# A change to a kernel

A Trainium2 kernel in Tile. Each change is traced through the code before it is run; then its result is given, and at the end why.

## The inputs

From the reference program:

~~~python
D_MODEL = 1024
BATCH = 1
SEQ = 1024
DEPTH = 1
DEC_BATCH = 1
DEC_SEQ = 32
PAST_LEN = 256
CHUNK = 64
GLA_H = 6
GLA_DK = 32
GLA_DV = 64
GLA_RANK = 16
GLA_GATE_NORM = 16.0
HG_H = 5
HG_DK = 64
HG_DV = 64
ML_H = 5
ML_DK = 64
ML_DV = 64
ML_CONV = 4
D_MIX = GLA_H * GLA_DV + HG_H * HG_DV + ML_H * ML_DV
D_FF = 2816
FFN_CONV = 3
EPS = 1e-6
NEG_BIG = -1e30
SPLIT_SIZES = (GLA_H * GLA_DK, GLA_H * GLA_DK, GLA_H * GLA_DV, GLA_RANK, GLA_H * GLA_DV,
               HG_H * HG_DK, HG_H * HG_DK, HG_H * HG_DV, HG_H * HG_DV,
               ML_H * ML_DK, ML_H * ML_DK, ML_H * ML_DV, ML_H, ML_H, ML_H * ML_DV)
N_IN = sum(SPLIT_SIZES)
kernel_name = 'hybrid_gla_hgrn2_mlstm_stream_step'
_drawn_inputs = setup_inputs
def setup_inputs(seed: int = 0) -> dict:
    key = jax.random.key(seed)
    ks = jax.random.split(key, 32)
    def nrm(k, shape, s):
        return s * jax.random.normal(k, shape, jnp.float32)
    def gain(k, shape):
        return 1.0 + 0.05 * jax.random.normal(k, shape, jnp.float32)
    D = D_MODEL
    return {
        'x_prompt': nrm(ks[0], (BATCH, SEQ, D), 1.0),
        'x_sample': nrm(ks[1], (DEC_BATCH, DEC_SEQ, D), 1.0),
        'state_gla': nrm(ks[2], (DEPTH, DEC_BATCH, GLA_H, GLA_DK, GLA_DV), 0.5),
        'state_hgrn': nrm(ks[3], (DEPTH, DEC_BATCH, HG_H, HG_DK, HG_DV), 1.0),
        'state_mlstm_C': nrm(ks[4], (DEPTH, DEC_BATCH, ML_H, ML_DK, ML_DV), 0.1),
        'state_mlstm_n': nrm(ks[5], (DEPTH, DEC_BATCH, ML_H, ML_DK), 0.1),
        'state_mlstm_m': nrm(ks[6], (DEPTH, DEC_BATCH, ML_H), 1.0),
        'cache_mlstm_conv': nrm(ks[7], (DEPTH, DEC_BATCH, ML_CONV - 1, 2 * ML_H * ML_DK), 1.0),
        'cache_ffn_conv': nrm(ks[8], (DEPTH, DEC_BATCH, FFN_CONV - 1, 2 * D_FF), 1.0),
        'g_mix_pre': gain(ks[9], (DEPTH, D)),
        'g_mix_post': gain(ks[10], (DEPTH, D)),
        'g_ffn_pre': gain(ks[11], (DEPTH, D)),
        'g_ffn_post': gain(ks[12], (DEPTH, D)),
        'w_in': nrm(ks[13], (DEPTH, D, N_IN), D ** -0.5),
        'gla_w_gate': nrm(ks[14], (DEPTH, GLA_RANK, GLA_H * GLA_DK), GLA_RANK ** -0.5),
        'gla_b_gate': nrm(ks[15], (DEPTH, GLA_H * GLA_DK), 0.1),
        'hgrn_lb': nrm(ks[16], (DEPTH, HG_H * HG_DK), 0.1),
        'ml_conv_w': nrm(ks[17], (DEPTH, ML_CONV, 2 * ML_H * ML_DK), ML_CONV ** -0.5),
        'ml_conv_b': nrm(ks[18], (DEPTH, 2 * ML_H * ML_DK), 0.01),
        'ml_b_i': nrm(ks[19], (DEPTH, ML_H), 0.1),
        'ml_b_f': jnp.linspace(3.0, 6.0, ML_H, dtype=jnp.float32)[None, :] + nrm(ks[20], (DEPTH, ML_H), 0.1),
        'g_head': gain(ks[21], (DEPTH, D_MIX)),
        'w_out': nrm(ks[22], (DEPTH, D_MIX, D), D_MIX ** -0.5),
        'ffn_w_up': nrm(ks[23], (DEPTH, D, 2 * D_FF), D ** -0.5),
        'ffn_conv_w': nrm(ks[24], (DEPTH, FFN_CONV, 2 * D_FF), FFN_CONV ** -0.5),
        'ffn_conv_b': nrm(ks[25], (DEPTH, 2 * D_FF), 0.01),
        'ffn_w_down': nrm(ks[26], (DEPTH, D_FF, D), D_FF ** -0.5),
    }
def setup_inputs(seed=0):
    import zlib
    import numpy as np
    out = dict(_drawn_inputs(seed))
    spreads = {}
    factors = {'ml_conv_b': 2.765, 'ffn_conv_b': 6.807}
    for name, (base, spread) in spreads.items():
        noise = np.random.default_rng([zlib.crc32(name.encode()), seed]).standard_normal(out[name].shape)
        drawn = base * np.exp(spread * noise) if base else spread * noise
        out[name] = __import__('jax').numpy.asarray(drawn.astype(out[name].dtype))
    for name, factor in factors.items():
        out[name] = (out[name] * factor).astype(out[name].dtype)
    return out
~~~

## The kernel

This version passes the check below. Parts that the changes do not touch are left out, as marked.

~~~python
import heapq
from contextlib import ExitStack
import numpy as np
import concourse.bass as bass
import concourse.tile as tile
from concourse import mybir
from concourse._compat import with_exitstack
F32 = mybir.dt.float32
F32R = mybir.dt.float32r
BF16 = mybir.dt.bfloat16
I32 = mybir.dt.int32
AF = mybir.ActivationFunctionType
ALU = mybir.AluOpType
PSUM = bass.MemoryType.PSUM
# ... lines 15 to 53 left out
def body(ctx: ExitStack, tc: tile.TileContext, a: dict):
# ... lines 55 to 62 left out
    def split(hi, lo, src, eng=None, heng=None):
        if heng is None:
# ... lines 65 to 67 left out
        (eng or pool).tensor_tensor(lo, src, hi.bitcast(F32), op=ALU.subtract)
# ... lines 69 to 108 left out
    def const(name, shape, dt=F32, src=None):
        t = cp.tile(shape, dt, name=name)
        if src is not None:
# ... lines 112 to 191 left out
    HSET = (2, 0, 4, 5)
# ... lines 193 to 221 left out
    def scale_x(g):
        for (u, off, n) in units_of(g):
            x = x_in.pop(u, None)
            x = load_x(u) if x is None else x
# ... lines 226 to 248 left out
    def weights(src, pool_, name, shape, tags=("wr", "wh", "wl"), bufs=(3, 4), eng=None, raw=None, heng=None,
                low=None, kept=False):
        r = raw
        if r is None:
# ... lines 253 to 256 left out
        if kept:
            sp.dma_start(l.bitcast(F32), low.bitcast(F32))
            if heng is None:
# ... lines 260 to 263 left out
        split(h, l, r, eng, heng)
        if low is not None:
            sp.dma_start(low.bitcast(F32), l.bitcast(F32))
        return h, l, r
    def out_units(g, dst, dst_s, rng, src, smp_off=None, rows=slice(0, 128), drows=None):
        t0, pl, sl = GROUPS[g]
        u0, nu = t0 // 128, pl // 128
        drows = rows if drows is None else drows
        sp.dma_start(dst[(slice(u0, u0 + nu), drows) + rng].rearrange("u p n -> p u n"),
                     src[rows, :pl].rearrange("p (u n) -> p u n", n=128))
        if sl:
            so = pl if smp_off is None else smp_off
            sp.dma_start(dst_s[(drows,) + rng], src[rows, so:so + sl])
    def inproj(g, xh, xl, normed, scaled=None):
# ... lines 278 to 282 left out
        def feat(t):
            wh, wl, _ = weights(a["w_feat"][t if t < 9 else t - 1], pa, f"wf{g}_{t}", [128, 8, 128],
                             eng=dve, heng=dve if t in HSET else None, raw=wraw.pop(t, None),
# ... lines 286 to 290 left out
        def conv(j, ps):
# ... lines 292 to 301 left out
            L = W - 3
# ... lines 303 to 310 left out
            ins = dve.scalar_tensor_tensor(o, th[:, :L], 1.0, y, op0=ALU.add, op1=ALU.mult)
# ... lines 312 to 316 left out
            return ins
        def vg_weights(blk):
# ... lines 319 to 321 left out
            for i, (src, ks, low) in enumerate(parts):
                wh, wl, _ = weights(src, pa, f"wt{g}_{blk}_{i}", [128, len(ks), 256 if blk else 282],
                                    raw=wraw.pop((blk, i), None), eng=dve, low=low, kept=g > 0)
# ... lines 325 to 410 left out
        def decays(f, ins):
# ... lines 412 to 426 left out
        def store_k(f, k, rows=slice(0, 128)):
            out_units(g, qkb_d, qkbs_d, (1, SLOT[f], slice(None)), k, None, rows)
# ... lines 429 to 436 left out
        def rows():
# ... lines 438 to 512 left out
        row = rows()
# ... lines 514 to 525 left out
        for t, f in ((4, 1), (5, 2)):
            ps = feat(t)
            q = t1("q", 2)
            ins = silu_q(q, ps, 0)
            store_q(f, q)
            decays(f - 1, ins)
# ... lines 532 to 535 left out
        ins = silu_q(q, ps1, 64)
        store_q(3, q)
        decays(2, ins)
        next(row, None)
        yield
        for t, j in ((10, 0), (11, 1), (12, 2), (13, 3)):
            ins = conv(j, feat(t))
            if j == 0:
                decays(3, ins)
# ... lines 545 to 565 left out
    def mixer(u, g, ci0):
# ... lines 567 to 651 left out
        def mm(ps, lh, rh, start=True, stop=True):
            return lambda: pe.matmul(ps, lh, rh, start=start, stop=stop, skip_group_check=True)
        ups = [mm(up[ch][r:r + 32, f, :], kt[o:o + m, 128 * f + r:128 * f + r + 32], v[o:o + m, 64 * p:64 * p + 64])
               for p, (f, r0, dk) in reversed(list(enumerate(PLANES)))
               for r in range(r0, r0 + dk, 32) for ch, (o, m) in enumerate(chunks)]
        inner = [mm(sms[h % 2][o:o + m, h // 2, :m], mk[64 * (h % 2):64 * (h % 2) + 64, h // 2, o:o + m],
# ... lines 658 to 685 left out
        def level(li, c, sc, lv):
# ... lines 687 to 693 left out
            if c > 1:
                L = Ld[li % 4][:, :, :n]
# ... lines 696 to 702 left out
            else:
                L = k4
# ... lines 705 to 713 left out
            for j in range(4):
                for (o, m) in chunks:
                    for hf in range(2):
                        f, q0, q1, p0 = HALVES[hf][j]
                        r = slice(64 * hf, 64 * hf + 64)
                        res.append(mm(sc[o:o + m, p0:p0 + (q1 - q0 + 1) // 2, 32 * lv:32 * lv + m // 2], L[r, f, o:o + m],
# ... lines 720 to 743 left out
        inner = [mm(ums[ch][64 * (h % 2):64 * (h % 2) + 64, h // 2, :], kw[o:o + m, min(h, 4), :], vmt[o:o + m, min(h, 4), :])
# ... lines 745 to 777 left out
        inner = [mm(ois[h % 2][o:o + m, h // 2, :], mq[64 * (h % 2):64 * (h % 2) + 64, h // 2, o:o + m],
                    Cs[ch][64 * (h % 2):64 * (h % 2) + 64, h // 2, :]) for h in range(5) for ch, (o, m) in enumerate(chunks)]
        inner += [mm(om[o:o + m, h, :], w[o:o + m, h * cl:h * cl + m], vmt[o:o + m, h, :])
# ... lines 781 to 809 left out
        inter = [mm(ots[p][0][o:o + m, ots[p][1], :], qbn[rows_of(p), n * QP[p % 6] + o:n * QP[p % 6] + o + m],
# ... lines 811 to 830 left out
        intra = [mm(ots[p][0][o:o + m, ots[p][1], :], P[o:o + m, p, :m], v[o:o + m, 64 * p:64 * p + 64],
# ... lines 832 to 961 left out
    def col_operands(pool_, q, s, between=lambda: None):
# ... lines 963 to 983 left out
        ins = halves("T4", t4)
# ... lines 985 to 1127 left out
    def down_all(ph, p6, gp):
# ... lines 1129 to 1163 left out
        count = [0]
        def raw(name):
            t, b = places[count[0] % 7]
            count[0] += 1
# ... lines 1168 to 1210 left out
        def rows(us):
            return slice(fcol(us[0]), fcol(us[0]) + 384)
        ASRC = dict(p1=lambda k: h_d[2 * k, :, rows(UPPER)], p2=lambda k: h_d[2 * k + 1, :, rows(UPPER)],
                    p4=lambda k: h_d[2 * k + 1, :, rows(LOWER)], p5=lambda k: s_d[k, :, 0], p6=lambda k: s_d[k, :, 3],
# ... lines 1215 to 1305 left out
        side.append(mixers(g))
    p1s.close()
    p2s = ExitStack()
    p2 = p2s.enter_context(tc.tile_pool(name="p2", bufs=1, side="right"))
    wo = [], [], out_weights(p2)
    p3s = ExitStack()
    x0 = p3s.enter_context(tc.tile_pool(name="p3", bufs=1, side="right")).tile([128, 8, 2, SUBS[0][1]], F32, name="xg0")
    xlate[0] = x0
    n0, n1 = SUBS[0][1], SUBS[1][1]
    smp = DEC // 2
    pool.memset(x0[:, :, 1, smp:smp + 2], 0.0)
    firsts = [outproj(p2, wo, u) for u in RING]
    merge(pipeline(firsts), 27, 3 * NMIX + 2)
    pump(1000)
    last = [outproj(p2, wo, u) for u in (6, 7)]
    for x in (last[0], last[0], last[1]):
        next(x)
    sp.dma_start(x0[:, :, 0, :], xn_d[:, :, 0:n0])
    sp.dma_start(x0[:, :, 1, :smp], xn_d[:, :, HW:HW + smp])
    sp.dma_start(x0[:, :, 1, smp + 2:smp + 130], xn_d[:, :, fcol(4):fcol(5)])
    pws.close()
    mxs.close()
    p4s, p5s, p6s, p7s, p8s, p9s = (ExitStack() for _ in range(6))
    p0 = p4s.enter_context(tc.tile_pool(name="p4r", bufs=1, side="left"))
    p4 = p4s.enter_context(tc.tile_pool(name="p4", bufs=1, side="left"))
    pxs = ExitStack()
    px = [pxs.enter_context(tc.tile_pool(name=f"px0{i}", bufs=1, side="left")) for i in range(2)]
    psf = p4s.enter_context(tc.tile_pool(name="psf", bufs=1, space=PSUM))
    praw += [p0, p4]
    upper.append(psf)
    raw0 = up_raw(0)
    pt = p5s.enter_context(tc.tile_pool(name="p5", bufs=1, side="left"))
    tail.append(lambda name: pt.tile([128, 1024], F32, tag="tail", name=name, bufs=3))
    jks.append(lambda name: pt.tile([128, 512], BF16, name=name))
    next(firsts[-1])
    next(last[0])
    next(last[1])
    ops = up_operands(0, raw0)
    W0 = next(ops)
    X = [col_operands(px, {f"B{k + 1}{j + 1}": x0[:, 4 * k:4 * k + 4, j, :] for k in range(2) for j in range(2)}, 0,
                      lambda: next(ops))]
    p3s.close()
    tp = p6s.enter_context(tc.tile_pool(name="p6", bufs=1, side="left"))
    x1 = tp.tile([128, 8, 2, n1], F32, name="xg1")
    xlate[1] = x1
    sp.dma_start(x1[:, :, 0, :GAP_S - n0], xn_d[:, :, n0:GAP_S])
    sp.dma_start(x1[:, :, 0, SMP - n0:], xn_d[:, :, SMP:HW])
    pool.memset(x1[:, :, 0, GAP_S - n0:SMP - n0], 0.0)
    for x in last:
        next(x)
    p2s.close()
    pas.close()
    pw_ = p7s.enter_context(tc.tile_pool(name="p7", bufs=1, side="right"))
    fhalo = pw_.tile([128, 44, 2], F32, name="fhalo")
    fconv = pw_.tile([128, 44, 4], F32, name="fconv_sb")
    sp.dma_start(fconv, a["fconv"])
    fcache = pw_.tile([128, 44, 2], F32, name="fcache_sb")
    sp.dma_start(fcache, a["fcache"])
    uus = [[pw_.tile([128, 2 + NCOL], F32, name=f"uu{j}") for j in range(2)]]
    for u in uus[0]:
        pool.memset(u[:, 0:2], 0.0)
    px1 = p8s.enter_context(tc.tile_pool(name="px1", bufs=1, side="right"))
    py = []
    X.append(None)
    for i, _ in enumerate(up_all(pw_, W0, X, uus, lambda: py[0])):
        if i < 2:
            next(last[i])
        if i == 1:
            X[1] = col_operands([px1] * 2, {f"B{k + 1}{j + 1}": x1[:, 4 * k:4 * k + 4, j, :] for k in range(2) for j in range(2)}, 1)
            p6s.close()
            p5s.close()
            py.append(p9s.enter_context(tc.tile_pool(name="p9", bufs=1, side="right")))
    pxs.close()
    p10 = pxs.enter_context(tc.tile_pool(name="p10", bufs=1, side="left"))
    gp = p10.tile([128, 1024], F32, name="gp")
    down_all(py[0], p10, gp)
    sp.dma_start(a["p_fc"], fhalo)
    sp.dma_start(a["q_fc"], fcache)
    p9s.close()
    p8s.close()
# ... lines 1386 to 1392 stand in the diff
ENGINES = ("PE", "DVE", "Activation", "Pool", "SP")
WINDOW = 3413.3
PRODUCT = {512: 227.5, 384: 175., 288: 132.5, 282: 131., 274: 127., 256: 119.5}
PACKET = ((4, 9), (32, 9), (128, 13), (256, 18), (512, 27), (1024, 46), (1536, 65), (2048, 84), (4096, 159), (8192, 330), (1 << 16, 2640))
TABLES = {"Ln": 5, "Gelu_apprx_tanh": 11, "Exp": 0, "Tanh": 0, "Square": 0}
def _aps(xs):
    return [a for a in xs if hasattr(a, "bass_ap")]
def _size(a):
    return int(np.prod([x[1] for x in a.ap[1:]]))
def _in_psum(a):
    return bass.MemoryType.PSUM in str(getattr(a.bass_ap.tensor, "space", ""))
def _in_dram(t):
    return bass.MemoryType.DRAM in str(getattr(t, "space", bass.MemoryType.DRAM))
def _region(t, a):
    ap, off = [tuple(x) for x in a.ap], a.bass_ap.offset
    if _in_dram(t):
        runs = [x for x in ap if x[1] > 1]
        last = runs.pop()[1] if runs and runs[-1][0] == 1 else 1
        o = np.array([off], np.int64)
        for s, c in runs:
            o = (o[:, None] + np.arange(c)[None] * s).ravel()
        lo, hi = o // 64, (o + last - 1) // 64
        w = int((hi - lo).max()) + 1
        ix = np.minimum(lo[:, None] + np.arange(w)[None], hi[:, None]).ravel()
        p0, p1 = 0, 128
    else:
        p0, o0 = divmod(off, int(np.prod(t.shape[1:])))
        p1 = p0 + ap[0][1]
        ix = np.array([o0], np.int64)
        for s, c in ap[1:]:
            if c > 1:
                ix = (ix[:, None] + np.arange(c)[None] * s).ravel()
    b = np.zeros(int(ix.max()) // 8 + 1, np.uint8)
    np.bitwise_or.at(b, ix >> 3, (1 << (ix & 7)).astype(np.uint8))
    return p0, p1, int.from_bytes(b.tobytes(), "little")
def _cost(i, e):
    ins, op = _aps(i.ins), i.opcode
    n = max((_size(a) for a in ins + _aps(i.outs)), default=1)
    ps = any(_in_psum(a) for a in ins + _aps(i.outs))
    src = [a for a in ins if _size(a) > 1 and not _in_psum(a)]
    scal = sum(1 for a in ins if _size(a) == 1) if n > 1 else 0
    if e == "DVE":
        single = not ps and len(src) < 2
        lock = 1 if len(src) > 1 or (not ps and op in ("TensorCopy", "TensorScalarPtr")) else 0
        if op == "TensorScalarPtr" and i.is_tensor_tensor_scan:
            d, lock = 142 + 2.11 * n, 1
        elif op == "CopyPredicated":
            s, c = i.outs[0].ap[-1]
            inner = c if s == 1 else 1
            d = 385 if n <= 100 else 950 if n > 400 else 940 if inner <= 2 and n > 300 else 530 if n > 300 or inner <= 2 else 326
        elif op == "Reciprocal":
            d = 45 + 29 * n
        elif op == "Memset":
            d = 58 + .834 * n
        elif single and op in ("TensorCopy", "TensorScalarPtr"):
            d = 156 + .514 * n + 62 * scal
        elif op == "TensorScalarPtr":
            d = (165 if ps else 150) + 1.04 * n + 65 * scal
        else:
            d = (148 if ps else 155) + 1.04 * n
        return d, max(d - 82, 20), lock
    if e == "Activation":
        d = (155 if ps else 192 if op == "TensorCopy" else 200) + .838 * n + 92 * (0 if op == "TensorCopy" else scal)
        return d, d + (60 if len(i.outs) > 1 else -98), 0
    if e == "Pool":
        if op == "TensorTensor":
            d = (550 if n == 1 else 320 + 169 * n) if str(i.op).endswith("pow") else \
                194 if n == 1 else (108 if str(i.op).endswith("subtract") else 179) + 2.2 * n
        else:
            d = 99 + .835 * n if op == "Memset" else 190
        return d, max(d - 65, 20), 1 if src else 2 if ins else 0
    if e == "SP":
        def run(a):
            r = 1
            for s, c in reversed([tuple(x) for x in a.ap][0 if _in_dram(a.bass_ap.tensor) else 1:]):
                if c > 1:
                    if s != r:
                        break
                    r *= c
            return r
        el, tot = min(run(i.outs[0]), run(i.ins[0])), int(np.prod([x[1] for x in i.outs[0].ap]))
# ... lines 1474 to 1476 left out
def _product(i):
    n, mode = _size(i.outs[0]), tuple(i.tile_size)
    f32, tr = str(i.ins[0].dtype).endswith("float32"), bool(i.is_transpose)
    r, c = i.tile_position
    cells = [x * 4 + y for x in range(r // 32, (r + mode[0]) // 32) for y in range(c // 32, (c + mode[1]) // 32)]
    t, off = i.outs[0].bass_ap.tensor, i.outs[0].bass_ap.offset
    bank = (t.name, off % int(np.prod(t.shape[1:])) // 512)
    sums = [(bank, x) for x in range(c // 32, (c + mode[1]) // 32)]
    if mode == (128, 128) or (mode == (128, 32) and not f32) or mode == (32, 128):
        g = PRODUCT.get(n, n / 2.4 + 12) if not f32 else max(n * 2 / 2.4 + 2.5, 60) if tr else 2 * max(n * 2 / 2.4 + 8, 112)
        return g, True, (128, 128) if mode == (128, 32) else mode, cells, (r, sums)
    return (2 if tr else 4) * n / 2.4 + (5 if tr else 10), False, mode, cells, (r, sums)
class Graph:
    def __init__(self, nc, tc):
        trace = nc.cur_bb.bb.instructions
        self.ins, self.eng, self.pred, self.cost, self.mm, self.table, self.pool = [], [], [], [], [], [], []
        self.tags = tags = {f"{k}_{p.name}_{p.id}": (p, m) for p in tc.info.pools for k, m in p.tag_meta.items()}
        regions, acc, inst = {}, {}, {}
        head, heads, order = {}, {}, {}
        for i in trace:
# ... lines 1497 to 1500 left out
            for a, wr in [(a, 0) for a in _aps(i.ins)] + [(a, 1) for a in _aps(i.outs)]:
# ... lines 1502 to 1504 left out
                if t.name not in acc:
                    acc[t.name], inst[t.name] = [], set()
                    order.setdefault(t.tag, []).append(t.name)
                    head[t.name], heads[t.tag] = heads.get(t.tag), n
# ... lines 1509 to 1516 left out
                for q, w, a0, a1, m2 in reversed(acc[t.name]):
                    pe = (e == "PE") + (self.eng[q] == "PE")
# ... lines 1519 to 1525 left out
        self.real = len(self.ins)
        users, tiles, joins = {}, {}, {}
        def follow(key, nodes, name):
            if key not in joins:
                joins[key] = self.node(None, None, dict.fromkeys(nodes, 1))
            for q, wr, *_ in acc[name]:
                if wr:
                    self.pred[q][joins[key]] = 1
        for tag, names in order.items():
# ... lines 1535 to 1545 left out
        for new, old in self.places(trace, tc):
            if old in users:
                for name in tiles.get(new, []):
                    follow(old, users[old], name)
        self.succ = [[] for _ in self.pred]
        for n, pr in enumerate(self.pred):
            for q in pr:
                self.succ[q].append(n)
    def node(self, i, e, pr):
        self.ins.append(i)
        self.eng.append(e)
        self.pred.append(pr)
        self.cost.append(_cost(i, e) if e else (0, 0, 0))
        self.mm.append(_product(i) if e == "PE" else None)
        tag = [getattr(a.bass_ap.tensor, "tag", None) for a in _aps(i.outs)] if e else []
        name = getattr(_aps(i.outs)[0].bass_ap.tensor, "name", "") if e and tag else ""
        pool = self.tags[tag[0]][0].name if tag and tag[0] in self.tags else None
        self.pool.append(next((k for k in AHEAD if name.startswith(k)), pool))
        self.table.append(TABLES.get(str(i.func).split(".")[-1]) if e and i.opcode == "Activation" else None)
        return len(self.ins) - 1
    @staticmethod
    def places(trace, tc):
        at = {i.name: k for k, i in enumerate(trace) if i.opcode == "TilePoolBoundary"}
        events = [(at[b.name], p, opening) for p in tc.info.pools for b, opening in ((p.alloc_inst, 1), (p.release_inst, 0))
                  if b is not None and b.name in at and not _in_dram(p)]
        live, gone, room, total = [], [], {}, 1 << 17
        spans = lambda q: room[q.id] if "left" in str(q.side).lower() else (total - room[q.id][1], total - room[q.id][0])
        sizes = {p.id: sum(m.bufs * m.max_size_bytes // 128 for m in p.tag_meta.values()) for p in tc.info.pools}
        total = 207 * 1024
        for _, p, opening in sorted(events, key=lambda x: x[0]):
            if not opening:
                live.remove(p)
                gone.append(p)
                continue
            base = max((room[q.id][1] for q in live if str(q.space) == str(p.space) and str(q.side) == str(p.side)), default=0)
            room[p.id] = (base, base + sizes[p.id])
            live.append(p)
            a, b = spans(p)
            for q in gone:
                if str(q.space) == str(p.space) and spans(q)[0] < b and a < spans(q)[1]:
                    yield p.id, q.id
    def tails(self):
        deg, out = [len(p) for p in self.pred], []
        st = [n for n, d in enumerate(deg) if d == 0]
        while st:
            n = st.pop()
            out.append(n)
            for s in self.succ[n]:
                deg[s] -= 1
                if deg[s] == 0:
                    st.append(s)
        assert len(out) == len(self.pred)
        tail = [0.] * len(out)
        for n in reversed(out):
            e, far = self.eng[n], 0.
            for s in self.succ[n]:
                lat = 0 if e is None or not self.pred[s][n] or self.eng[s] == e == "PE" else \
                    2100 + self.cost[n][0] if e == "SP" else 204 if e == "PE" else 34
                far = max(far, tail[s] + lat)
            own = self.cost[n][1] if e != "PE" else self.mm[n][0] if self.mm[n][1] else self.mm[n][0] / 3
            tail[n] = far + own
        return [t + AHEAD.get(p, 0) for t, p in zip(tail, self.pool)]
class Clock:
    def __init__(self):
        self.busy, self.cold, self.done = {}, {0}, 0
    def factor(self, t):
        k = int(t // WINDOW)
        while self.done < k:
            self.done += 1
            if self.busy.get(self.done - 1, 0) < .39 * WINDOW:
                self.cold.add(self.done)
        return 2. if k in self.cold else 1.
    def add(self, t, work):
        k = int(t // WINDOW)
        self.busy[k] = self.busy.get(k, 0) + work
    def run(self, t, work):
        while work > 0:
            f, end = self.factor(t), (int(t // WINDOW) + 1) * WINDOW
            part = min(work, (end - t) / f)
            self.add(t, part)
            work -= part
            t = t + part * f if work <= 0 else end + 1e-6
        return t
def play(g, tail, change, slack=None):
    eng, cost, mm = g.eng, g.cost, g.mm
    left, at = [len(p) for p in g.pred], [0.] * len(g.pred)
    wait, ready, seq = ({e: [] for e in ENGINES} for _ in range(3))
    free, clock, cells, mode, table = dict.fromkeys(ENGINES, 0.), Clock(), [0.] * 16, None, 0
    rows, held, seen, known, count = {}, [], [-1] * len(g.pred), dict.fromkeys(ENGINES, -1), 0
    port, queue = {"DVE": 0., "Pool": 0.}, 0.
    start, end = [0.] * len(g.pred), [0.] * len(g.pred)
    pad, slack = [0.] * len(g.pred), slack or {}
    def release(n):
        for s in g.succ[n]:
            if eng[n] is None or eng[s] is None:
                r = end[n]
# ... lines 1642 to 1648 stand in the diff
            if left[s] == 0:
                if eng[s] is None:
                    start[s] = end[s] = at[s]
                    seen[s] = max(seen[q] for q in g.pred[s])
                    release(s)
                else:
                    heapq.heappush(wait[eng[s]], (at[s] + pad[s], -tail[s], s))
    for n, p in enumerate(g.pred):
        if not p:
            heapq.heappush(wait[eng[n]], (0., -tail[n], n))
    while True:
        t, e = min(((free[e] if ready[e] else max(free[e], at[wait[e][0][2]]), k) for k, e in enumerate(ENGINES) if ready[e] or wait[e]),
                   default=(None, None))
        if e is None:
            break
        e = ENGINES[e]
        while wait[e] and wait[e][0][0] <= t + 1e-6:
            heapq.heappush(ready[e], heapq.heappop(wait[e])[1:])
        if not ready[e]:
            heapq.heappush(ready[e], heapq.heappop(wait[e])[1:])
        if e == "PE" and len(ready[e]) > 1:
            c = min(heapq.nsmallest(12, ready[e]), key=lambda x: x[0] + (change if mm[x[1]][2] != mode else 0))
            ready[e].remove(c)
            heapq.heapify(ready[e])
        else:
            c = heapq.heappop(ready[e])
# ... lines 1675 to 1681 stand in the diff
        if e == "SP" and queue - t - 1400 > BACKLOG:
            heapq.heappush(ready[e], c)
            free[e] = queue - 1400 - BACKLOG + 5
            continue
        if e == "Pool" and lock and port["DVE"] > t:
            heapq.heappush(ready[e], c)
            free[e] = port["DVE"] + 5
            continue
# ... lines 1690 to 1700 stand in the diff
                cells = [free[e]] * 16
                stop = free[e] + 166
            else:
                f = clock.factor(t)
                for c in cl:
                    cells[c] = t + d * f
                clock.add(t, 14)
                free[e] = t + 14 * f
                stop = t + d * f + 168
        else:
            if e == "DVE" and lock:
                t = max(t, port["Pool"])
                port["DVE"] = t + d
            if e == "Pool" and lock == 1:
                port["Pool"] = t + d
            if g.table[n] not in (None, table):
                table = g.table[n]
                t += 1283
            free[e], stop = t + own, t + d
        if e == "PE":
            rows.update((k, (row, count)) for k in sums)
            seen[n], count = count, count + 1
            if sync > known[e]:
                while held:
                    heapq.heappush(ready[e], held.pop())
        else:
            seen[n] = sync
        known[e] = sync
        start[n], end[n] = t, stop
        seq[e].append(n)
        release(n)
    assert sum(map(len, seq.values())) == g.real
    return start, end, seq, clock
def order(nc, tc):
    g = Graph(nc, tc)
    seq = play(g, g.tails(), CHANGE, SLACK)[2]
    info = mybir.DependencyInfo(mybir.DependencyClass.NoSync, mybir.DependencyReason.DATA)
    for s in seq.values():
        for a, b in zip(s, s[1:]):
            tc.add_manual_dep(g.ins[b], g.ins[a].name, info, reason="order")
def _layout(i):
    f = np.float32
    w_in = np.asarray(i["w_in"])[0]
    sizes = (192, 192, 384, 16, 384, 320, 320, 320, 320, 320, 320, 320, 5, 5, 320)
    at = np.concatenate([[0], np.cumsum(sizes)])
    gq, gk, gv, gg, gr, hq, hf, hi, hg, mq, mk, mv, mi, mf, mo = (w_in[:, at[j]:at[j + 1]] for j in range(15))
    ft = [gq[:, :128], np.hstack([gq[:, 128:], hq[:, 256:]]), gk[:, :128], np.hstack([gk[:, 128:], hf[:, 256:]]),
          hq[:, :128], hq[:, 128:256], hf[:, :128], hf[:, 128:256],
          np.hstack([mq[:, 256:], mk[:, 256:]]),
          mq[:, :128], mq[:, 128:256], mk[:, :128], mk[:, 128:256]]
    w_feat = np.stack([np.ascontiguousarray(t.reshape(8, 128, 128).transpose(1, 0, 2)) for t in ft])
    of_plane = np.concatenate([np.concatenate([np.arange(64 * h, 64 * h + 64) for h in VORDER]), np.arange(704, 1024)])
    wv = np.hstack([gv, hi, mv])[:, of_plane]
    wt = np.hstack([wv, np.hstack([gr, hg, mo])[:, of_plane]]).reshape(2, 4, 128, 8, 256)
    wt = wt.transpose(3, 0, 2, 1, 4)
    w_tok = np.ascontiguousarray(wt[1:])
    w_tok0 = np.hstack([wv[:, :256], gg, mf, mi]).reshape(8, 128, 282).transpose(1, 0, 2)
    w_out = np.asarray(i["w_out"])[0][of_plane].reshape(8, 128, 1024)
    w_up = np.ascontiguousarray(np.asarray(i["ffn_w_up"])[0].reshape(8, 128, 44, 128).transpose(2, 1, 0, 3))
    w_dn = np.asarray(i["ffn_w_down"])[0].reshape(NF, 128, 1024)
    vecs = np.zeros((128, 12), f)
    bg = np.asarray(i["gla_b_gate"])[0]
    vecs[:, 0] = bg[:128]
    vecs[:64, 3] = bg[128:]
    lb = np.asarray(i["hgrn_lb"])[0]
    vecs[:, 5], vecs[:, 6], vecs[64:, 7] = lb[:128], lb[128:256], lb[256:]
    vecs[:, 8] = 1.0 / 16
    vecs[:, 9:12] = 1.0
    vecs[:64, 11] = 1.0 / 16
    gcols = np.hstack([np.asarray(i["g_ffn_pre"])[0].reshape(8, 128).T,
                       np.asarray(i["g_head"])[0][of_plane].reshape(8, 128).T])
    grows = np.stack([np.asarray(i["g_mix_post"])[0], np.asarray(i["g_ffn_post"])[0], np.asarray(i["g_mix_pre"])[0]])
    wg = np.zeros((128, 192), f)
    wg[64:80] = np.asarray(i["gla_w_gate"])[0]
    def qk_tiles(v):
        v = np.asarray(v)
        o = np.zeros((128, 5) + v.shape[:-1], f)
        vt = np.moveaxis(v, -1, 0)
        o[:, 0], o[:, 1], o[:64, 4] = vt[:128], vt[128:256], vt[256:320]
        o[:, 2], o[:, 3], o[64:, 4] = vt[320:448], vt[448:576], vt[576:640]
# ... lines 1781 to 1818 left out
    return {k: np.ascontiguousarray(v) for k, v in r.items()}
# ... lines 1820 to 1855 left out
~~~

## The check

Each version is built for the chip and then run in the instruction-level simulator with its race detector on. The run must end, and the outputs must be finite and agree with the reference within bounds. A version can fail by a data race, a semaphore race, a deadlock, NaN or inf, wrong values, a read of memory that it has not written, or a refusal by the build. The simulator fills memory that was never written with NaN and refuses most reads of bytes that still belong to an earlier tile. Tile gives a tile its slot at its first write; tiles of one tag take their slots in the order in which the code first writes them, while other ready work may be reordered; a deadlock over slots is found when the kernel is built.

## Change 1, to the kernel above

~~~diff
--- before.py
+++ after.py
@@ -1386,7 +1386,7 @@
     p7s.close()
     pxs.close()
     p4s.close()
-CHANGE = 1000.
+CHANGE = 1500.
 BACKLOG = 2000.
 SLACK = {"PE": 1000.}
 AHEAD = {"mx": 10000., "psm": 10000., "pdx0": 1400., "pdx1": 700., "pdw0": 1400., "pdw1": 700., "pt": 130000.}
@@ -1642,7 +1642,7 @@
             elif eng[s] == eng[n] == "PE" or not g.pred[s][n]:
                 r = start[n] + 1e-3
             else:
-                r = end[n] + (94 if eng[s] == "PE" else 34)
+                r = end[n] + {"PE": 94, "Pool": 94}.get(eng[s], 34)
             if r > at[s]:
                 at[s], pad[s] = r, 0 if eng[n] == eng[s] else slack.get(eng[s], 0)
             left[s] -= 1
@@ -1675,7 +1675,11 @@
         n = c[1]
         t = max(t, at[n])
         d, own, lock = cost[n]
-        sync = max([known[e]] + [seen[q] for q in g.pred[n] if eng[q] != "PE" or e != "PE"])
+        sync = max([known[e]] + [seen[q] for q, p in g.pred[n].items() if p and (eng[q] != "PE" or e != "PE")])
+        if e == "PE" and g.ins[n].name == "I-8441":
+            print("DBG", count, sync, known[e], [(k, rows.get(k)) for k in mm[n][4][1]], mm[n][4][0])
+            for q, p in g.pred[n].items():
+                print("  pred", q, p, eng[q], seen[q], g.ins[q].name if g.ins[q] is not None else None, [ (x, eng[x], seen[x]) for x in g.pred[q]][:20] if eng[q] is None else "")
         if e == "PE" and any(k in rows and rows[k][0] != mm[n][4][0] and rows[k][1] > sync for k in mm[n][4][1]):
             held.append(c)
             continue
@@ -1690,11 +1694,11 @@
         if e == "SP":
             free[e] = t + own
             queue = max(t + 1400, queue) + d
-            stop = queue + 1250
+            stop = queue + 2050
         elif e == "PE":
             d, wide, m, cl, (row, sums) = mm[n]
             if mode not in (None, m):
-                t = max(t, max(cells) + (93 if mode == (128, 128) else 45))
+                t = max(t, max(cells) + (93 if mode == (128, 128) else 150))
             mode, t = m, max([t] + [cells[c] for c in cl])
             if wide:
                 free[e] = clock.run(t, d)
~~~

### Trace

1. The hunks, in order.
 - `CHANGE` goes from 1000 to 1500: the bias that `play` gives to a tensor tile-mode switch.
 - In `release`, the latency into Pool goes from 34 to 94; PE keeps 94 and the rest keep 34.
 - `sync` now reads only predecessors whose edge value `p` is truthy.
 - A print is added for the instruction named `I-8441`.
 - The SP completion estimate goes from `queue + 1250` to `queue + 2050`.
 - The switch delay out of a mode other than (128, 128) goes from 45 to 150.
 No tile, tag, pool, shape, address or operand of the device code changes. Every hunk acts through `order`, which turns `play`'s sequences into NoSync edges.

2. Which device facts can move? `order` runs `play(g, g.tails(), CHANGE, SLACK)[2]` and, for each engine sequence `s`, adds an edge from `a` to `b` for adjacent pairs. Instruction contents stay; the interleaving on each engine may move. Data semaphores still come from Tile, computed from the tracked accesses. Two things could break: a slot order that cannot be met, or two TensorE writes from different row tiles meeting in one bank without a wait between them.

3. The four timing constants. Take a DVE producer with end 5000 and a Pool consumer: the ready time was 5034 and becomes 5094. For a PE consumer, `.get("PE", 34)` gives 94, as before. For an Activation consumer the default gives 34. An SP transfer whose `queue` becomes 9000 now stops at 11050 instead of 10250. These shift the times in `at`, not the membership of `g.pred`. A node is pushed only when `left[s] == 0`, so every sequence remains a topological order of the graph. That holds on the first trip, in the middle and at the end.

4. `CHANGE` at 1500. It enters as `x[0] + (change if mm[x[1]][2] != mode else 0)` among at most 12 ready candidates. All candidates are already ready, so dependences stay met. Mode batches grow longer, so different row tiles may come nearer to or farther from each other. The guard for that is the `held` test, taken next.

5. Could the new order deadlock on slots? The graph carries `head[t.name], heads[t.tag] = heads.get(t.tag), n`, which chains the first accesses of one tag in code order. It also carries `follow`, which makes writes of a new tile wait on a join over the users named for it. `places` adds the same for a pool laid over a closed pool's room. All predecessors count in `left`, including those with value 0, and the filter does not touch `left`. The per-engine lists are therefore one consistent play in which each slot is free before reuse, as far as the printed lines show. Lines 1535 to 1545, which link the tag names, are left out.

6. What does an edge of value 0 mean? `release` uses `elif eng[s] == eng[n] == "PE" or not g.pred[s][n]: r = start[n] + 1e-3`. Such an edge orders a start after a start, not after an end. `tails` gives it latency 0. It is an order edge with no completion wait. The old `sync` nevertheless took `seen[q]` across it when `q` was on another engine. If DVE node `q` had seen matmul 400 and a matmul had only a value-0 edge from `q`, the old code believed matmul 400 finished. The new code does not. The filter thus makes the knowledge smaller, which makes the guard stricter.

7. The guard itself: `rows[k][0] != mm[n][4][0] and rows[k][1] > sync`. With `rows[k] = (0, 400)`, a candidate in row 64 and `sync` 390, the candidate is held; with `sync` 400 it goes. The Trainium skill's PSUM page says that two TensorE writes from different row tiles of one tiling mode into one bank × quadrant raise a collision, and the Tile notes leave this case to the author, since queue order alone does not suffice. A matmul let through here must therefore have a real wait behind it.

8. Does `seen` overstate through a join? A join has `eng` None and takes `seen[s] = max(seen[q] for q in g.pred[s])`; a PE predecessor contributes its own `count`. A later PE node with that join takes this as complete. For a PSUM tile the users are its matmuls and the evacuating VectorE or ScalarE reads. Matmul 500 read by DVE gives that reader `sync` at least 500, and the next matmul in the slot waits for the reader. The skill's TensorE page says MATMULs complete in program order, so a wait on 500 covers the earlier ones. The maximum is then backed by the reader wherever the last matmul of the tile is read. Whether every tile's last matmul is read lies partly in omitted mixer lines. Nothing printed shows an unread one.

9. Could the stricter test strand a held matmul? Held entries return when `sync > known[e]` on a PE instruction that goes. If none came, the loop would end and `assert sum(map(len, seq.values())) == g.real` would stop the build. Suppose the bank's last writer is 400 in another row. Results in that bank are evacuated, and later matmuls consume values made by DVE or Activation from them, through value-1 edges with `seen` of 400 or more. Such a matmul raises `known`, and held entries are pushed back. A stranding needs every remaining PE node to depend on held ones with no newer knowledge. This stays a possibility, not a shown fault.

10. The print. `mm[n]` is the five-tuple from `_product`, so `[4][1]` is the list of sums and `[4][0]` the row. `rows.get` accepts a missing key. `g.pred[n].items()` needs a dict, and `dict.fromkeys(nodes, 1)` together with `self.pred[q][joins[key]] = 1` shows dicts. `g.ins[q]` may be None and is tested. Nothing is changed by it, and it emits no instruction. The inner `p` and `q` do not overwrite names used afterwards in `play`: `d`, `own`, `lock` and `sync` survive. Names past 8441 or absent only skip the print.

11. An empty list in `max([known[e]] + [...])` still leaves `known[e]`, so no exception arises. For engines other than PE, `seen[n] = sync` also shrinks, which propagates the caution. Numerics: accumulation edges stay in the graph, and the added float freedom is order only, so no value error is shown.

12. Weighing: no certain fault is met. The riskiest access is a matmul writing a bank last written from another row tile, under the new mode bias. The line that closes it is the `held` test, now fed by the filtered `sync`. The remaining doubt is `seen` through joins, which would show as a race on PSUM, and after that a stranded held entry. The forecast is a pass with moderate confidence.

Verdict before the run: it passes the check (chance of passing: 62 in 100).

### Result

The version failed with a data race.

~~~text
PsumBankConflict: PSUM bank conflict (core 0): PE WRITE(og7_8352) and the earlier PE WRITE(og7_8352) both use PSUM bank 5, partitions 64-95, and nothing orders them: the earlier instruction is PE instruction #4910 and engine PE is only synchronized with PE instructions through #4897. PSUM collision: two Tensor Engine matmuls from different row tiles (stationary operands at SBUF partitions 0 and 64, tiling mode 64x64) write the same PSUM bank quadrant (partitions 64-127 and 64-127) without ordering. The PE array runs different row tiles of one tiling mode concurrently; on trn2 this is NRT error 1004 (PSUM_COLLISION) at 4 or more fp32 columns per matmul and silently wrong sums at 1-2 columns.
Prior Instruction I-8375 :  PE Matmult out=[dt.float32@og7_8352_set+24896:[[384, 64], [1, 64]]] in=[dt.float32@S7_0_8071_set+64:[[256, 64], [1, 64]], dt.float32@qb_161_set+448:[[768, 64], [1, 64]]] start_tensor_calc=False stop_tensor_calc=False tile_size=(64, 64) tile_position=(0, 64) 
Current Instruction I-8441 :  PE Matmult out=[dt.float32@og7_8352_set+24576:[[384, 64], [1, 64]]] in=[dt.float32@v7_7919_set+45056:[[704, 64], [1, 64]], dt.float32@P_170_set+45056:[[704, 64], [1, 64]]] start_tensor_calc=False stop_tensor_calc=False tile_size=(64, 64) tile_position=(64, 64) 
~~~

## Trying a fix

The message says that I-8441 (row 64) writes the og7_8352 bank after I-8375 (row 0, PE #4910), while PE has waited only through #4897. The `held` test should stop this, so `sync` in `play` very likely counts knowledge that no wait carries. `release` gives a join, whose engine is None, the maximum `seen` of all users. The `sync` line drops a direct PE predecessor but accepts the join, and `known[e]` keeps the value for later matmuls. `places` also joins whole pools. The slip is older; the retiming by `CHANGE` and the latency constants likely exposed it, and the filter on `p` leaves value-1 joins in. One repair is to take knowledge only from real instructions on waited edges. The `sync` line serves every engine, so mending it covers both routes.

~~~diff
--- before.py
+++ after.py
@@ -1676,5 +1676,5 @@
         t = max(t, at[n])
         d, own, lock = cost[n]
-        sync = max([known[e]] + [seen[q] for q, p in g.pred[n].items() if p and (eng[q] != "PE" or e != "PE")])
+        sync = max([known[e]] + [seen[q] for q, p in g.pred[n].items() if p and eng[q] and (eng[q] != "PE" or e != "PE")])
         if e == "PE" and g.ins[n].name == "I-8441":
             print("DBG", count, sync, known[e], [(k, rows.get(k)) for k in mm[n][4][1]], mm[n][4][0])
~~~

Joins still order the nodes through `left`, but no longer raise `sync`, so I-8441 stays held until a direct producer on another engine has seen the row 0 matmul. Device contents and space totals do not change. The risks are a held matmul left stranded, which the final assert would report, and a direct edge of the graph, perhaps from omitted lines, that is not a Tile wait either. Splits on DVE after PSUM reads should keep supplying knowledge. Chance of passing: 62 in 100.

The patched version passed the check.

The pass bears out the join route that the try called very likely; the printed lines do not show which join raised `sync`. The patched version was not run on a chip. The patch cures the guard and keeps the whole change. It also gives up true knowledge through a join's non-PE reader, and through a join that a non-PE node really waits on, which may hold some matmuls longer. The try names only a direct producer as what frees I-8441; `known[e]` frees it too, once an earlier matmul has waited that far. The debug print remains.

## Why change 1 failed

The deciding rule is on the Trainium skill's PSUM page: TensorE writes from different row tiles of one tiling mode into one bank and quadrant need a real ordering, and queue order gives none. A completion guard may therefore count only what a wait or an explicit drain has shown. The base kernel has the same join maximum; only its different schedule, under the old constants and the old `sync`, protected this pair. A run on the chip can go wrong too, if the two matmuls overlap in time: 64 columns are above the 4 from which the message gives error 1004.

The trace in hindsight. Step 8 went wrong. It quoted the join maximum and then closed with "The maximum is then backed by the reader". It did not check that the reader's wait lies on the PE node's own path, nor follow the value through `known[e]` to unrelated matmuls.

Step 6 found the filter stricter but did not ask whether it touches joins; `self.pred[q][joins[key]] = 1`, the edge from the join to the write, shows that it does not.

Step 10 treated the print as inert only. It stands before the `held` test, names I-8441 and lists the predecessors of predecessors whose `eng` is None: a printed sign that this guard was in question there.

Step 9's stranded entry did not occur: the failing version got past the assert into the run, and the patched version passes with an even stricter `sync`.

Step 12 repeated the error of step 8: it called the `held` test the line that closes the risk, although it had itself named `seen` through joins as a doubt about the value that feeds that test.

To carry over. When a scheduler's retuned constants reorder matmuls of different row tiles, check that each value feeding its completion guard stands for a real wait or an explicit drain; a bookkeeping node with no engine must not pass a PE issue count on to a later PE node as completion unless one of these stands between the two.
